# A change to a kernel

A Trainium2 kernel in Tile. Each change is traced through the code before it is run; then its result is given, and at the end why.

## The inputs

From the reference program:

~~~python
D_MODEL = 1024
BATCH = 1
SEQ = 1024
DEPTH = 1
N_ATTN_HEADS = 4
ATTN_HEAD_DIM = 64
ATTN_V_DIM = 2 * ATTN_HEAD_DIM
ATTN_QK_WIDTH = N_ATTN_HEADS * 2 * ATTN_HEAD_DIM
ATTN_WIDTH = N_ATTN_HEADS * ATTN_V_DIM
ROPE_THETA = 10000.0
Q_BLOCK = 128
CONV_WIDTH = 512
CONV_SIZE = 3
PEER_HEADS = 8
PEER_N_KEYS = 128
PEER_N_EXPERTS = PEER_N_KEYS * PEER_N_KEYS
PEER_HALF_DIM = 128
PEER_TOPK = 16
TOKEN_CHUNK = 128
NORM_EPS = 1e-6
IN_SIZES = (ATTN_QK_WIDTH, ATTN_QK_WIDTH, ATTN_WIDTH, CONV_WIDTH, CONV_WIDTH, CONV_WIDTH, D_MODEL, D_MODEL)
IN_WIDTH = 2 * ATTN_QK_WIDTH + ATTN_WIDTH + 3 * CONV_WIDTH + 2 * D_MODEL
kernel_name = "hybrid_diffattn_shortconv_peer_block"
_drawn_inputs = setup_inputs
def setup_inputs(seed: int = 0) -> dict:
    key = jax.random.key(seed)
    ks = jax.random.split(key, 20)
    f32 = jnp.float32
    n = lambda k, shape, sc: jax.random.normal(k, shape, f32) * sc
    return {
        "x": n(ks[0], (BATCH, SEQ, D_MODEL), 1.0),
        "attn_norm_w": 1.0 + n(ks[1], (DEPTH, D_MODEL), 0.01),
        "w_in": n(ks[2], (DEPTH, D_MODEL, IN_WIDTH), D_MODEL ** -0.5),
        "lambda_q1": n(ks[3], (DEPTH, ATTN_HEAD_DIM), 0.1),
        "lambda_k1": n(ks[4], (DEPTH, ATTN_HEAD_DIM), 0.1),
        "lambda_q2": n(ks[5], (DEPTH, ATTN_HEAD_DIM), 0.1),
        "lambda_k2": n(ks[6], (DEPTH, ATTN_HEAD_DIM), 0.1),
        "subln_w": 1.0 + n(ks[7], (DEPTH, ATTN_V_DIM), 0.01),
        "conv_w": n(ks[8], (DEPTH, CONV_SIZE, CONV_WIDTH), CONV_SIZE ** -0.5),
        "w_proj_attn": n(ks[9], (DEPTH, ATTN_WIDTH, D_MODEL), ATTN_WIDTH ** -0.5),
        "w_proj_conv": n(ks[10], (DEPTH, CONV_WIDTH, D_MODEL), CONV_WIDTH ** -0.5),
        "w_out": n(ks[11], (DEPTH, D_MODEL, D_MODEL), D_MODEL ** -0.5),
        "ffn_norm_w": 1.0 + n(ks[12], (DEPTH, D_MODEL), 0.01),
        "w_query": n(ks[13], (DEPTH, D_MODEL, PEER_HEADS * 2 * PEER_HALF_DIM), D_MODEL ** -0.5),
        "sub_keys": n(ks[14], (DEPTH, PEER_HEADS, 2, PEER_N_KEYS, PEER_HALF_DIM), PEER_HALF_DIM ** -0.5),
        "expert_u": n(ks[15], (DEPTH, PEER_N_EXPERTS, D_MODEL), D_MODEL ** -0.5),
        "expert_v": n(ks[16], (DEPTH, PEER_N_EXPERTS, D_MODEL), PEER_HEADS ** -0.5),
        "final_norm_w": 1.0 + n(ks[17], (D_MODEL,), 0.01),
    }
def setup_inputs(seed=0):
    import zlib
    import numpy as np
    out = dict(_drawn_inputs(seed))
    spreads = {}
    factors = {'attn_norm_w': 2.833,
     'lambda_q1': 12.741,
     'lambda_q2': 64.0,
     'subln_w': 40.488,
     'ffn_norm_w': 28.192,
     'final_norm_w': 33.034,
     'lambda_k1': 3.14}
    for name, (base, spread) in spreads.items():
        noise = np.random.default_rng([zlib.crc32(name.encode()), seed]).standard_normal(out[name].shape)
        drawn = base * np.exp(spread * noise) if base else spread * noise
        out[name] = __import__('jax').numpy.asarray(drawn.astype(out[name].dtype))
    for name, factor in factors.items():
        out[name] = (out[name] * factor).astype(out[name].dtype)
    return out
~~~

## The kernel

This version passes the check below. Parts that the changes do not touch are left out, as marked.

~~~python
from contextlib import ExitStack
import numpy as np
import concourse.bass as bass
import concourse.tile as tile
from concourse import mybir
from concourse._compat import with_exitstack
from concourse.masks import make_identity
F32 = mybir.dt.float32
BF16 = mybir.dt.bfloat16
F32R = mybir.dt.float32r
I32 = mybir.dt.int32
U32 = mybir.dt.uint32
AF = mybir.ActivationFunctionType
ALU = mybir.AluOpType
AX = mybir.AxisListType
PSUM = bass.MemoryType.PSUM
P = 128
S = 1024
D = 1024
NT = S // P
KD = D // P
GROUPS = ((0, 2), (2, 4), (6, 2))
DENSE = 1
GB = GROUPS[DENSE][1] * P
NB = GROUPS[DENSE][1]
B0 = GROUPS[DENSE][0]
ATILES = [t for g, (t0, n) in enumerate(GROUPS) if g != DENSE for t in range(t0, t0 + n)]
NH = 4
DH = 64
HM = 2 * NH
CW = 512
CT = CW // P
PH = 8
NK = 128
TOPK = 16
EPS = 1e-6
LAMBDA_INIT = 0.2
NEG = -3.0e38
KB = 2
NE = PH * TOPK
UVT = 5
# ... lines 42 to 50 stand in the diff
POOL_EVERY = (2, 2, 4, 4)
W_HOW = "pava"
TLS = True
ATT = ((8, 2), (6, 2), (4, 1))
@with_exitstack
def block_kernel(ctx, tc, x, wqkv, wcols, wpr, wo, wq, skT, uv, uT, an_w, fn_w, fin_w, sub_w,
                 conv_w, lq1, lk1, lq2, lk2, cosT, sinT, out):
    nc = tc.nc
    V, A, PL, PE, SP = nc.vector, nc.scalar, nc.gpsimd, nc.tensor, nc.sync
    left, right = ExitStack(), ExitStack()
    ctx.callback(left.close)
    ctx.callback(right.close)
    def pool(name, bufs=1, stack=None, **kw):
        return (stack or left).enter_context(tc.tile_pool(name=name, bufs=bufs, **kw))
    def rpool(name, bufs=1, stack=None):
        return (stack or right).enter_context(tc.tile_pool(name=name, bufs=bufs, side="right"))
    def pspool(name, bufs, stack):
        return pool(name, bufs, stack, space=PSUM)
    const = pool("const")
    tiny = pool("tiny", 4)
    idxp = pool("idxp", len(ATILES))
    dram = pool("dram", space=bass.MemoryType.DRAM)
    h_d = dram.tile([S, D], F32, name="h_d")
    hn_d = dram.tile([S, D], F32, name="hn_d")
    sc_d = dram.tile([S, 2 * PH * NK], F32, name="sc_d")
    xT_d = dram.tile([P, KD, S], F32, name="xT_d")
    kT_d = dram.tile([NH, P, 2, S], F32, name="kT_d")
    v_d = dram.tile([NH, P, NT, P], F32, name="v_d")
    hnT_d = dram.tile([P, KD, GB], F32, name="hnT_d")
# ... lines 80 to 84 left out
    iota = const.tile([P, NK], F32, name="iota")
    PL.iota(iota, pattern=[[1, NK]], base=0, channel_multiplier=0, allow_small_or_imprecise_dtypes=True)
    nlam = const.tile([P, 1], F32, name="nlam")
    def rows_bcast(pl, src, n, name):
        t = pl.tile([P, n], F32, name=name)
        SP.dma_start(out=t, in_=bass.AP(tensor=src.tensor, offset=src.offset, ap=[[0, P], [1, n]]))
        return t
    with ExitStack() as st:
# ... lines 93 to 96 left out
        for i in range(2):
            V.scalar_tensor_tensor(ltmp, lv[2 * i], 1.0, lv[2 * i + 1], op0=ALU.mult, op1=ALU.mult,
                                   accum_out=lsum[:, i:i + 1])
# ... lines 100 to 103 left out
    pro = ExitStack()
# ... lines 105 to 107 left out
    SP.dma_start(out=subw, in_=sub_w)
    V.tensor_scalar(subw, subw, 0.5 * (1.0 - LAMBDA_INIT), None, op0=ALU.mult)
    cw_t = pcon.tile([P, CT, 3], F32, name="cw_t")
    SP.dma_start(out=cw_t, in_=conv_w)
    cos_t = pcon.tile([P, NT, DH], F32, name="cos_t")
    SP.dma_start(out=cos_t, in_=cosT.rearrange("(n p) d -> p n d", p=P))
    sin_t = pcon.tile([P, NT, DH], F32, name="sin_t")
    SP.dma_start(out=sin_t, in_=sinT.rearrange("(n p) d -> p n d", p=P))
    halo = pcon.tile([P, len(GROUPS), KD, 2], F32, name="halo")
    zedge = pcon.tile([P, CT, 1], F32, name="zedge")
    ps = {}
    gens = []
    def start(gen, us):
        gens.append([gen, us, us])
        return gens[-1]
    def tick(us):
        for g in list(gens):
            g[1] -= us
            while g in gens and g[1] <= 0:
                g[1] += g[2]
                if next(g[0], "end") == "end":
                    gens.remove(g)
    def drain(g):
        if g in gens:
            gens.remove(g)
            for _ in g[0]:
                pass
# ... lines 135 to 140 left out
    def norm_rows(src, w_b, dst, junk, tag):
        ss = tiny.tile([P, 1], F32, name=f"ss_{tag}", tag=f"ss_{tag}")
        A.activation(junk, src, AF.Square, accum_out=ss)
        r = rstd_of(ss, D, 1, tag)
        V.scalar_tensor_tensor(dst, src, r, w_b, op0=ALU.mult, op1=ALU.mult)
    def four_transposes(dst, srcs):
        pt = ps['g'].tile([P, 4, P], F32, name="pt", tag="g")
        for k, s in enumerate(srcs):
            PE.transpose(out=pt[:, k, :], in_=s, identity=ident)
        A.copy(out=dst, in_=pt)
        tick(0.25)
    def transposes(src, dst, t0):
        for k0 in range(0, KD, 4):
            four_transposes(dst[:, k0:k0 + 4, t0:t0 + P],
                            [src[:, (k0 + k) * P:(k0 + k + 1) * P] for k in range(4)])
    def unit(wp, src, c):
        t = wp.tile([P, 2048], F32, name="w", tag="w")
        SP.dma_start(out=t, in_=src)
        return t.rearrange("p (k c) -> p k c", c=c)
    def units_k(wp, src, n):
        u = [unit(wp, src[n, i], 512) for i in range(2)]
        return [u[k // 4][:, k % 4, :] for k in range(KD)]
    def gemm(pd, lhs, rhs, us=0.853):
        n = len(lhs)
        for i in range(n):
            PE.matmul(pd, lhsT=lhs[i], rhs=rhs[i], start=i == 0, stop=i == n - 1)
        tick(us * n)
    def kts(t, sl):
        return [t[:, k, sl] for k in range(t.shape[1])]
    def row(wk, name):
        return wk.tile([P, D], F32, name=name, tag="row")
    def half(wk, name, n=512):
        return wk.tile([P, n], F32, name=name, tag="half")
    def rope(wk, pq, c, s):
        n = DH // 2
        pv = pq.rearrange("p (h d) -> p h d", d=DH)
        a, b = (half(wk, f"rope_{i}", pq.shape[1]) for i in "ab")
        av, bv = (t.rearrange("p (h d) -> p h d", d=DH) for t in (a, b))
        if len(c.shape) == 4:
            pv, av, bv = (t.rearrange("p (i m) d -> p i m d", m=2) for t in (pv, av, bv))
        V.tensor_tensor(out=av, in0=pv, in1=c, op=ALU.mult)
        V.tensor_tensor(out=bv[..., :n], in0=pv[..., n:], in1=s[..., :n], op=ALU.mult)
        V.tensor_tensor(out=bv[..., n:], in0=pv[..., :n], in1=s[..., n:], op=ALU.mult)
        V.tensor_add(a, a, b)
        return a.rearrange("p (h d) -> p h d", d=DH)
    def hm_transposes(st, dst):
        for h0 in range(0, st.shape[1], 4):
            four_transposes(dst[:, h0:h0 + 4, :],
                            [st[:, h0 + k].rearrange("p a d -> p (a d)") for k in range(4)])
    def stacked(wk, name, n=HM):
        t = wk.tile([P, D], F32R, name=name, tag="row")[:, :n * 2 * DH]
        return t.rearrange("p (h a d) -> p h a d", a=2, d=DH)
    def keys_values(xA):
        with ExitStack() as st:
            ps["g"] = pspool("ps_kv", 8, st)
# ... lines 196 to 294 stand in the diff
            wk = pool("convw", 5, stack=st)
            for ct in range(CT):
                if ct % 2 == 0:
                    wb, wc, wx = (unit(wring, wcols[2 * j + ct // 2], 256) for j in range(3))
                cs = slice((ct % 2) * P, (ct % 2 + 1) * P)
                z = wk.tile([P, n + 2], F32, name="z", tag="z", bufs=2)
                pc = ps['g'].tile([P, n], F32, name="pc", tag="g")
                gemm(pc, kts(wc, cs), allk)
                c = half(wk, "c", n)
                A.copy(out=c, in_=pc)
                px = ps['g'].tile([P, n], F32, name="px", tag="g")
                gemm(px, kts(wx, cs), allk)
                V.tensor_mul(z[:, 1:n + 1], px, c)
                if g == 0:
                    V.memset(z[:, 0:1], 0.0)
                else:
                    V.tensor_copy(out=z[:, 0:1], in_=zedge[:, ct, :])
                if g < len(GROUPS) - 1:
                    ph = ps['g'].tile([P, 4], F32, name="ph", tag="g")
                    for j, w in enumerate((wc, wx)):
                        gemm(ph[:, 2 * j:2 * j + 2], kts(w, cs), kts(halo[:, g], slice(0, 2)), 0.1)
                    hh = tiny.tile([P, 4], F32, name="hh", tag="hh")
                    V.tensor_copy(out=hh, in_=ph)
# ... lines 318 to 321 left out
                y = half(wk, "y", n)
                V.tensor_scalar(y, z[:, 0:n], cw_t[:, ct, 0:1], None, op0=ALU.mult)
                V.scalar_tensor_tensor(y, z[:, 1:n + 1], cw_t[:, ct, 1:2], y, op0=ALU.mult, op1=ALU.add)
                V.scalar_tensor_tensor(y, z[:, 2:n + 2], cw_t[:, ct, 2:3], y, op0=ALU.mult, op1=ALU.add)
                pb = ps['g'].tile([P, n], F32, name="pb", tag="g")
                gemm(pb, kts(wb, cs), allk)
                V.scalar_tensor_tensor(uTc[:, ct, :], pb, 0.5, y, op0=ALU.mult, op1=ALU.mult)
    def merge(n, wring, xT, j, src, mT):
        allk = kts(xT, slice(0, n))
        with ExitStack() as st:
            wk = pool("mrgw", 3, stack=st)
            for dt in range(KD):
                if dt % 4 == 0:
                    wp = unit(wring, wpr[j, dt // 4], 512)
                if dt % 2 == 0:
                    wg = unit(wring, wcols[6 + 4 * j + dt // 2], 256)
                pg = ps['g'].tile([P, n], F32, name="pg", tag="g")
                gemm(pg, kts(wg, slice((dt % 2) * P, (dt % 2 + 1) * P)), allk)
                sg = half(wk, "sg", n)
                A.activation(sg, pg, AF.Tanh, scale=0.5)
                py = ps['g'].tile([P, n], F32, name="py", tag="g")
                gemm(py, kts(wp, slice((dt % 4) * P, (dt % 4 + 1) * P)), kts(src, slice(0, n)))
                dst = mT[:, dt, :] if j == 1 else sg
                V.scalar_tensor_tensor(dst, sg, 1.0, py, op0=ALU.add, op1=ALU.mult)
                if j == 0:
                    PL.tensor_add(mT[:, dt, :], mT[:, dt, :], sg)
    def mix(t0, nt, keep_hn, wring, mT, hnT):
        with ExitStack() as st:
            wk = pool("mixw", 6, stack=st)
            fn_b = rows_bcast(pool("mixn", stack=st), fn_w, D, "fn_b")
            xts = []
            for i in range(nt):
# ... lines 354 to 364 stand in the diff
                        SP.dma_start(out=h_d[tt * P:(tt + 1) * P, :], in_=xt)
                        hn = row(wk, "hn")
# ... lines 367 to 397 stand in the diff
        V.max_index(out=i16[:, 0:8], in_max=v16[:, 0:8], in_values=vals)
        V.match_replace(out=tmp, in_to_replace=v16[:, 0:8], in_values=vals, imm_value=NEG)
        V.max(out=v16[:, 8:16], in_=tmp)
        V.max_index(out=i16[:, 8:16], in_max=v16[:, 8:16], in_values=tmp)
    def select_gen(small, tt, ev, gw):
        hh = PH // 2
        sh = [P, hh, TOPK, TOPK]
        s3 = [P, hh, TOPK]
        t = small
        for a in range(2):
            sc = t([P, PH, NK], F32, "sc")
            SP.dma_start(out=sc, in_=sc_d[tt * P:(tt + 1) * P, a * PH * NK:(a + 1) * PH * NK]
                         .rearrange("p (h c) -> p h c", c=NK))
            sv, si = t([P, PH, TOPK], F32, "sv"), t([P, PH, TOPK], U32, "si")
            for hp in range(PH):
                top16(t, sc[:, hp, :], NK, sv[:, hp, :], si[:, hp, :])
                yield
            sf = t([P, PH, TOPK], F32, "sf")
            V.tensor_copy(out=sf, in_=si)
            svv = sv.rearrange("p (h q) k -> p h q k", q=2)
            sfv = sf.rearrange("p (h q) k -> p h q k", q=2)
            tv, ti = t(s3, F32, "tv"), t(s3, U32, "ti")
            cd = t(sh, F32, "cd")
            V.tensor_tensor(out=cd, in0=svv[:, :, 0, :].unsqueeze(3).broadcast_to(sh),
                            in1=svv[:, :, 1, :].unsqueeze(2).broadcast_to(sh), op=ALU.add)
            yield
            for h in range(hh):
                top16(t, cd[:, h].rearrange("p a b -> p (a b)"), TOPK * TOPK, tv[:, h, :], ti[:, h, :])
                yield
            for j, (op, n) in enumerate(((ALU.logical_shift_right, 4), (ALU.bitwise_and, 15))):
                pi, pf = t(s3, U32, "pi"), t(s3, F32, "pf")
                V.tensor_scalar(pi, ti, n, None, op0=op)
                V.tensor_copy(out=pf, in_=pi)
                oh = t(sh, F32, "cd")
                V.tensor_tensor(out=oh, in0=pf.unsqueeze(3).broadcast_to(sh),
                                in1=iota[:, :TOPK].unsqueeze(1).unsqueeze(1).broadcast_to(sh), op=ALU.is_equal)
                PL.tensor_tensor(out=oh, in0=oh, in1=sfv[:, :, j, :].unsqueeze(2).broadcast_to(sh), op=ALU.mult)
                V.tensor_reduce(out=ev[j][:, a * 64:(a + 1) * 64].rearrange("p (h k) -> p h k", k=TOPK), in_=oh,
                                axis=AX.X, op=ALU.add)
                yield
            dv = t(s3, F32, "dv")
            V.tensor_tensor(out=dv, in0=tv, in1=tv[:, :, 0:1].broadcast_to(s3), op=ALU.subtract)
            A.activation(tv, dv, AF.Exp)
            zz = t([P, hh], F32, "zz")
            V.tensor_reduce(out=zz, in_=tv, axis=AX.X, op=ALU.add)
            V.reciprocal(out=zz, in_=zz)
            V.tensor_tensor(out=gw[:, a * 64:(a + 1) * 64].rearrange("p (h k) -> p h k", k=TOPK), in0=tv,
                            in1=zz.unsqueeze(2).broadcast_to(s3), op=ALU.mult)
            yield
    def experts_of(small):
        return [small([P, NE], F32, f"e{j}") for j in range(2)]
    def arena(gat):
        free = [gat.tile([P, 2 * D], F32, name="uvt", tag="uvt", bufs=UVT) for _ in range(2)]
        used, made = [0, 0], {}
        def t(shape, dt, name):
            if name not in made:
                n = int(np.prod(shape[1:]))
                b = next(b for b in range(2) if used[b] + n <= 2 * D)
                made[name] = free[b][:, used[b]:used[b] + n]
                used[b] += n
            v = made[name].bitcast(dt)
            names = "abcd"[:len(shape) - 1]
            if len(names) == 1:
                return v
            return v.rearrange(f"p ({' '.join(names)}) -> p {' '.join(names)}",
                               **{x: k for x, k in zip(names, shape[1:])})
        return t
    def select_a(gat, tiles):
        for tt in tiles:
            idx = idxp.tile([P, NE], I32, name="idx", tag="idx")
            gw = idxp.tile([P, NE], F32, name="gw", tag="gw")
            t = arena(gat)
            ev = experts_of(t)
# ... lines 471 to 485 stand in the diff
            for b in range(P // WT):
                buf = wf.tile([P, NK, WT], F32, name="wbuf", tag="wbuf", bufs=1)
                for q in range(0, WT, WQ):
# ... lines 489 to 496 stand in the diff
                        if how == "a":
                            A.activation(o1[:, t, :], iota, AF.Abs, bias=n1[:, tk])
                            A.activation(o1[:, t, :], o1[:, t, :], AF.Relu, scale=nw[:, tk], bias=w[:, tk])
# ... lines 500 to 513 stand in the diff
                yield
            tt, idx, gw = sels[c]
            hn = gat.tile([P, D], F32, name="hng", tag="hng")
            SP.dma_start(out=hn, in_=hn_d[tt * P:(tt + 1) * P, :])
            acc = gat.tile([P, D], F32, name="acc", tag="acc")
            SP.dma_start(out=acc, in_=h_d[tt * P:(tt + 1) * P, :])
# ... lines 520 to 567 stand in the diff
            merge(n, wring, xT, 1, uTc, mT)
# ... lines 569 to 598 stand in the diff
    hp = pool("hp")
    hacc = hp.tile([P, NB, D], F32, name="hacc")
    SP.dma_start(out=hacc, in_=h_d[B0 * P:B0 * P + GB, :].rearrange("(i p) d -> p i d", p=P))
    hh = hp.tile([P, KD, GB], F32R, name="hnh")
    hl = hp.tile([P, KD, GB], F32R, name="hnl")
    with ExitStack() as st:
        hr = pool("hr", 4, stack=st)
        for k in range(0, KD, 2):
            t = hr.tile([P, 2, GB], F32, name="hraw", tag="hraw")
            SP.dma_start(out=t, in_=hnT_d[:, k:k + 2, :])
# ... lines 609 to 615 stand in the diff
        A.copy(out=hi, in_=t)
        lo = dn.tile(shape, F32R, name=f"{tag}l", tag=f"{tag}l", bufs=bufs)
        eng.tensor_sub(lo, t, hi.bitcast(F32))
        return hi, lo
    def passes(ps, lhs, rhs, first, last):
        n = len(lhs)
        for k in range(n):
            for j, (a, b) in enumerate(((0, 0), (0, 1), (1, 0))):
                PE.matmul(ps, lhsT=lhs[k][a], rhs=rhs[k][b],
                          start=first and k == 0 and j == 0, stop=last and k == n - 1 and j == 2)
        tick(0.213 * 3 * n)
    wts = {}
    def expert_in(i):
        b = i // BLK
        if i % BLK == 0:
            wts[b] = dn.tile([P, GB // WT, BLK, WT], F32, name="wt", tag="wt", bufs=1)
            SP.dma_start(out=wts[b], in_=w_d[:, :, i:i + BLK, :].rearrange("c p i t -> p c i t"))
        ur = dn.tile([P, D], F32, name="ur", tag="ur", bufs=2)
        SP.dma_start(out=ur, in_=uT[i])
        u = split(ur, "uh", 2, [P, D], PL)
        z = ps_z.tile([P, GB], F32, name="z", tag="z")
        passes(z, [(u[0][:, k * P:(k + 1) * P], u[1][:, k * P:(k + 1) * P]) for k in range(KD)],
               [(hh[:, k, :], hl[:, k, :]) for k in range(KD)], True, True)
        p = dn.tile([P, GB], F32, name="pr", tag="pr", bufs=1)
        A.activation(p, z, AF.Gelu)
        V.tensor_mul(p.rearrange("p (c t) -> p c t", t=WT), p.rearrange("p (c t) -> p c t", t=WT),
                     wts[b][:, :, i % BLK, :])
        return split(p, "ph", 5, [P, GB], V)
    def expert_v(i):
        vr = dn.tile([P, D], F32, name="vr", tag="vr", bufs=2)
        SP.dma_start(out=vr, in_=uv[i * P:(i + 1) * P, D:])
        return split(vr, "vh", 4, [P, D], V)
    def expert_out(pv, vv):
        for t in range(NB):
            for hf in range(2):
                ds = slice(hf * 512, (hf + 1) * 512)
                ps = ps_v.tile([P, 512], F32, name="pout", tag="v")
# ... lines 653 to 655 left out
    pv, vv = [], []
    for i in range(NK):
        pv.append(expert_in(i))
        if i % BLK == 0 and i:
            expert_out(pv[:BLK], vv)
            pv, vv = pv[BLK:], []
        vv.append(expert_v(i))
    expert_out(pv, vv)
    drain(gather)
# ... lines 665 to 667 left out
        SP.dma_start(out=out[(B0 + t) * P:(B0 + t + 1) * P, :], in_=y)
# ... lines 669 to 678 left out
def kernel(**inputs):
# ... lines 680 to 708 left out
    args = [nc.dram_tensor(k, v.shape, mybir.dt.from_np(v.dtype), kind="ExternalInput").ap() for k, v in arrays.items()]
    args.append(nc.dram_tensor("out_0", (S, D), F32, kind="ExternalOutput").ap())
# ... lines 711 to 714 left out
~~~

## The check

Each version is built for the chip and then run in the instruction-level simulator with its race detector on. The run must end, and the outputs must be finite and agree with the reference within bounds. A version can fail by a data race, a semaphore race, a deadlock, NaN or inf, wrong values, a read of memory that it has not written, or a refusal by the build. The simulator fills memory that was never written with NaN and refuses most reads of bytes that still belong to an earlier tile. Tile gives a tile its slot at its first write; tiles of one tag take their slots in the order in which the code first writes them, while other ready work may be reordered; a deadlock over slots is found when the kernel is built.

## Change 1, to the kernel above

~~~diff
--- before.py
+++ after.py
@@ -42,9 +42,9 @@
 BLK = 4
 WT = 32
 WQ = 8
-GATHER_B = 5.9
-GATHER_A = 8.0
-GATHER_DENSE = 10.4
+GATHER_PRO = (0, 2.4, 4.0)
+GATHER_ATT = 10.0
+GATHER_DENSE = 5.2
 SEL_STEP = 1.5
 W_STEP = 2.6
 LATER = 0
@@ -196,99 +196,165 @@
             wk = pool("kvw", 10, stack=st)
             wp = pool("kvwt", 4, stack=st)
             an_b = rows_bcast(pool("kvn", stack=st), an_w, D, "an_b")
-            wkk = units_k(wp, wqkv, 1)
-            wv = units_k(wp, wqkv, 2)
-            for tt in range(NT):
+            def x_norm(tt):
+                xt = wk.tile([P, D], F32, name="xt", tag="xt", bufs=3)
+                SP.dma_start(out=xt, in_=x[tt * P:(tt + 1) * P, :])
+                xn = row(wk, "xn")
+                norm_rows(xt, an_b, xn, xn, "x")
+                return xn
+            def x_transposes(tt, xn):
                 if tt < GROUPS[0][1]:
                     dst, t0 = xA, tt * P
                 else:
                     dst, t0 = row(wk, "xTs").rearrange("p (k t) -> p k t", t=P), 0
-                xt = row(wk, "xt")
-                SP.dma_start(out=xt, in_=x[tt * P:(tt + 1) * P, :])
-                xn = row(wk, "xn")
-                norm_rows(xt, an_b, xn, xn, "x")
                 transposes(xn, dst, t0)
                 if tt >= GROUPS[0][1]:
-                    SP.dma_start(out=xT_d[:, :, tt * P:(tt + 1) * P], in_=dst)
+                    PL.dma_start(out=xT_d[:, :, tt * P:(tt + 1) * P], in_=dst)
                 for g, (g0, _) in enumerate(GROUPS[1:]):
                     if tt == g0:
                         V.tensor_copy(out=halo[:, g], in_=dst[:, :, 0:2])
-                lhs = kts(dst, slice(t0, t0 + P))
-                pk = ps['g'].tile([P, HM * DH], F32, name="pk", tag="g")
+                return kts(dst, slice(t0, t0 + P))
+            xn = x_norm(0)
+            wkk = units_k(wp, wqkv, 1)
+            wv = units_k(wp, wqkv, 2)
+            lhs = x_transposes(0, xn)
+            for tt in range(NT):
+                pk = ps["g"].tile([P, HM * DH], F32, name="pk", tag="g")
                 gemm(pk, lhs, wkk)
+                if tt < NT - 1:
+                    xn = x_norm(tt + 1)
+                pv = ps["g"].tile([P, NH * P], F32, name="pv", tag="g")
+                gemm(pv, lhs, wv)
                 bc = [t[:, tt, :].unsqueeze(1).broadcast_to([P, HM, DH]) for t in (cos_t, sin_t)]
                 kr = rope(wk, pk, *bc)
                 kst = stacked(wk, "kst")
                 A.copy(out=kst[:, :, 0, :], in_=kr)
                 V.tensor_sub(kst[:, :, 1, :], kr, kst[:, :, 0, :].bitcast(F32))
+                if tt < NT - 1:
+                    lhs = x_transposes(tt + 1, xn)
                 kt = row(wk, "kt").rearrange("p (h t) -> p h t", t=P)
                 hm_transposes(kst.bitcast(F32), kt)
-                pv = ps['g'].tile([P, NH * P], F32, name="pv", tag="g")
-                gemm(pv, lhs, wv)
                 vt = half(wk, "vt").rearrange("p (h e) -> p h e", e=P)
                 A.copy(out=vt, in_=pv.rearrange("p (h e) -> p h e", e=P))
                 for h in range(NH):
-                    SP.dma_start(out=kT_d[h, :, :, tt * P:(tt + 1) * P], in_=kt[:, 2 * h:2 * h + 2, :])
-                SP.dma_start(out=v_d.rearrange("h p n e -> p h n e")[:, :, tt, :], in_=vt)
+                    PL.dma_start(out=kT_d[h, :, :, tt * P:(tt + 1) * P], in_=kt[:, 2 * h:2 * h + 2, :])
+                PL.dma_start(out=v_d.rearrange("h p n e -> p h n e")[:, :, tt, :], in_=vt)
     def attention(t0, nt, wring, xT, aT, rows, kvb):
         n = nt * P
         with ExitStack() as st:
             wk = pool("attw", rows, stack=st)
-            qp = pool("attq", 1, stack=st)
+            hk = pool("atth", 4, stack=st)
+            qp = pool("attq", 2, stack=st)
             kvp = pool("attkv", kvb, stack=st)
             w = units_k(wring, wqkv, 0)
             bc = [t[:, t0:t0 + nt, :].unsqueeze(2).broadcast_to([P, nt, 2, DH]) for t in (cos_t, sin_t)]
-            for h in range(NH):
-                kT = kvp.tile([P, 2, S], F32R, name="kT", tag="kT")
-                PL.dma_start(out=kT, in_=kT_d[h])
-                vk = kvp.tile([P, NT, P], F32, name="vk", tag="vk")
-                SP.dma_start(out=vk, in_=v_d[h])
-                pq = ps['g'].tile([P, n], F32, name="pq", tag="g")
+            def load_k(h):
+                if h < NH and h not in kTs:
+                    kTs[h] = kvp.tile([P, 2, S], F32R, name="kT", tag="kT")
+                    PL.dma_start(out=kTs[h], in_=kT_d[h])
+            def load_v(h):
+                if h < NH and h not in vks:
+                    vks[h] = kvp.tile([P, NT, P], F32, name="vk", tag="vk")
+                    SP.dma_start(out=vks[h], in_=v_d[h])
+            def queries(h):
+                pq = ps["g"].tile([P, n], F32, name="pq", tag="g")
                 for i in range(nt):
                     gemm(pq[:, i * P:(i + 1) * P], kts(xT, slice(i * P, (i + 1) * P)),
                          [u[:, h * P:(h + 1) * P] for u in w], 0.213)
-                qr = rope(wk, pq, *bc)
+                    if i < nt - 1:
+                        yield
+                qr = rope(hk, pq, *bc)
                 qh, ql = stacked(wk, "qh", 2 * nt), stacked(wk, "ql", 2 * nt)
                 A.activation(qh, qr.unsqueeze(2).broadcast_to([P, 2 * nt, 2, DH]), AF.Copy, scale=DH ** -0.5)
                 for d in range(2):
                     V.scalar_tensor_tensor(ql[:, :, d, :], qr, DH ** -0.5, qh[:, :, d, :].bitcast(F32),
                                            op0=ALU.mult, op1=ALU.subtract)
+                yield
                 qT = qp.tile([P, 2, 2 * nt, P], F32R, name="qT", tag="qT")
                 for j, s in enumerate((qh, ql)):
                     hm_transposes(s.bitcast(F32), qT[:, j])
-                at = half(wk, "at", n).rearrange("p (i e) -> p i e", e=P)
-                ss = tiny.tile([P, nt], F32, name="ss_a", tag="ss_a")
-                for i in range(nt):
-                    pm, rz = [], tiny.tile([P, 2], F32, name="rz", tag="rz")
-                    zs = tiny.tile([P, 2], F32, name="zs", tag="zs")
-                    for m in range(2):
-                        pss = ps['s'].tile([P, S], F32, name="ps", tag="s")
-                        for hf in range(2):
-                            for j in range(2):
-                                PE.matmul(pss[:, hf * 512:(hf + 1) * 512], lhsT=qT[:, j, 2 * i + m, :],
-                                          rhs=kT[:, m, hf * 512:(hf + 1) * 512], start=j == 0, stop=j == 1)
-                        tick(0.853)
-                        nm = tiny.tile([P, 1], F32, name="nm", tag="nm")
-                        V.tensor_reduce(out=nm, in_=pss, axis=AX.X, op=ALU.max, negate=True)
-                        p = row(wk, f"p{m}")
-                        A.activation(p, pss, AF.Exp, bias=nm, accum_out=zs[:, m:m + 1])
-                        pm.append(p)
-                    V.reciprocal(out=rz, in_=zs)
-                    V.scalar_tensor_tensor(rz[:, 1:2], rz[:, 1:2], nlam, zs[:, 0:1], op0=ALU.mult, op1=ALU.mult)
-                    V.scalar_tensor_tensor(pm[0], pm[1], rz[:, 1:2], pm[0], op0=ALU.mult, op1=ALU.add)
-                    dT = row(wk, "dT").rearrange("p (k t) -> p k t", t=P)
-                    transposes(pm[0], dT, 0)
-                    po = ps['g'].tile([P, P], F32, name="po", tag="g")
-                    gemm(po, kts(dT, slice(0, P)), kts(vk, slice(0, P)), 0.213)
-                    A.activation(at[:, i, :], po, AF.Copy, scale=rz[:, 0:1])
-                    jk = tiny.tile([P, P], F32, name="jk", tag="jk", bufs=1)
-                    A.activation(jk, at[:, i, :], AF.Square, accum_out=ss[:, i:i + 1])
+                qs[h] = qT
+            def scores_of(h, i):
+                pss = []
+                for m in range(2):
+                    pt = ps["s"].tile([P, S], F32, name="ps", tag="s")
+                    for hf in range(2):
+                        for j in range(2):
+                            PE.matmul(pt[:, hf * 512:(hf + 1) * 512], lhsT=qs[h][:, j, 2 * i + m, :],
+                                      rhs=kTs[h][:, m, hf * 512:(hf + 1) * 512], start=j == 0, stop=j == 1)
+                    tick(0.853)
+                    pss.append(pt)
+                return pss
+            def exps(pss):
+                zs = tiny.tile([P, 2], F32, name="zs", tag="zs")
+                pm = []
+                for m in range(2):
+                    nm = tiny.tile([P, 1], F32, name="nm", tag="nm")
+                    V.tensor_reduce(out=nm, in_=pss[m], axis=AX.X, op=ALU.max, negate=True)
+                    p = row(wk, f"p{m}")
+                    A.activation(p, pss[m], AF.Exp, bias=nm, accum_out=zs[:, m:m + 1])
+                    pm.append(p)
+                return pm, zs
+            def difference(pm, zs):
+                rz = tiny.tile([P, 2], F32, name="rz", tag="rz")
+                V.reciprocal(out=rz, in_=zs)
+                V.scalar_tensor_tensor(rz[:, 1:2], rz[:, 1:2], nlam, zs[:, 0:1], op0=ALU.mult, op1=ALU.mult)
+                V.scalar_tensor_tensor(pm[0], pm[1], rz[:, 1:2], pm[0], op0=ALU.mult, op1=ALU.add)
+                return rz
+            def head_out(h):
+                at, ss = ats[h]
                 r = rstd_of(ss, P, nt, "a")
                 V.tensor_mul(at, at, r.unsqueeze(2).broadcast_to([P, nt, P]))
-                pt = ps['g'].tile([P, n], F32, name="pt", tag="g")
+                yield
+                pt = ps["g"].tile([P, n], F32, name="pt", tag="g")
                 for i in range(nt):
                     PE.transpose(out=pt[:, i * P:(i + 1) * P], in_=at[:, i, :], identity=ident)
                 A.activation(aT[:, h, :], pt, AF.Copy, scale=subw)
+            qs, kTs, vks, ats, side = {}, {}, {}, {}, []
+            load_k(0)
+            load_v(0)
+            def side_step():
+                while side:
+                    if next(side[0], "end") != "end":
+                        return
+                    side.pop(0)
+            for _ in queries(0):
+                pass
+            seq = [(h, i) for h in range(NH) for i in range(nt)]
+            pm, zs = exps(scores_of(0, 0))
+            for k, (h, i) in enumerate(seq):
+                if i == 0:
+                    at = half(hk, "at", n).rearrange("p (i e) -> p i e", e=P)
+                    ats[h] = at, tiny.tile([P, nt], F32, name="ss_a", tag="ss_a")
+                    if h + 1 < NH:
+                        if kvb > 1:
+                            load_k(h + 1)
+                            load_v(h + 1)
+                        side.append(queries(h + 1))
+                at, ss = ats[h]
+                p0 = pm[0]
+                rz = difference(pm, zs)
+                if nt == 2 or i == nt - 1:
+                    while h + 1 < NH and h + 1 not in qs and i == nt - 1:
+                        side_step()
+                if i == nt - 1:
+                    load_k(h + 1)
+                pss = scores_of(*seq[k + 1]) if k + 1 < len(seq) else None
+                dT = row(wk, "dT").rearrange("p (k t) -> p k t", t=P)
+                transposes(p0, dT, 0)
+                if pss:
+                    pm, zs = exps(pss)
+                side_step()
+                po = ps["g"].tile([P, P], F32, name="po", tag="g")
+                gemm(po, kts(dT, slice(0, P)), kts(vks[h], slice(0, P)), 0.213)
+                A.activation(at[:, i, :], po, AF.Copy, scale=rz[:, 0:1])
+                jk = tiny.tile([P, P], F32, name="jk", tag="jk", bufs=1)
+                A.activation(jk, at[:, i, :], AF.Square, accum_out=ss[:, i:i + 1])
+                if i == nt - 1:
+                    load_v(h + 1)
+                    side.append(head_out(h))
+            while side:
+                side_step()
     def conv(g, n, wring, xT, uTc):
         allk = kts(xT, slice(0, n))
         with ExitStack() as st:
@@ -354,11 +420,12 @@
                 tt = t0 + i
                 xts.append(row(wk, "xt2"))
                 SP.dma_start(out=xts[i], in_=x[tt * P:(tt + 1) * P, :])
+            later = []
             for j in range(2):
                 w = units_k(wring, wo, j)
                 for i in range(nt):
                     tt, xt = t0 + i, xts[i]
-                    ph = ps['g'].tile([P, 512], F32, name="ph2", tag="g")
+                    ph = ps["g"].tile([P, 512], F32, name="ph2", tag="g")
                     gemm(ph, kts(mT, slice(i * P, (i + 1) * P)), w)
                     V.tensor_add(xt[:, j * 512:(j + 1) * 512], ph, xt[:, j * 512:(j + 1) * 512])
                     if j == 1:
@@ -367,31 +434,39 @@
                         norm_rows(xt, fn_b, hn, hn, "h")
                         if keep_hn:
                             SP.dma_start(out=hn_d[tt * P:(tt + 1) * P, :], in_=hn)
-                        transposes(hn, hnT, i * P)
-    def scores(t0, nt, wring, hnT):
+                        if later:
+                            transposes(*later.pop(0))
+                        later.append((hn, hnT, i * P))
+            transposes(*later.pop(0))
+    def scores(t0, nt, wring, hnT, sk, done):
         with ExitStack() as st:
             wk = pool("scow", 4, stack=st)
-            sk = pool("scok", stack=st).tile([P, 2 * PH, NK], F32, name="sk")
-            SP.dma_start(out=sk, in_=skT)
             n = 2 * P
+            def finish(q, dst, hp):
+                pc = ps["g"].tile([P, 2, NK], F32, name="pcs", tag="g")
+                for i in range(2):
+                    PE.matmul(pc[:, i, :], lhsT=q[:, i * P:(i + 1) * P], rhs=sk[:, hp, :], start=True, stop=True)
+                tick(0.427)
+                s = half(wk, "scs", n).rearrange("p (i c) -> p i c", c=NK)
+                A.copy(out=s, in_=pc)
+                A.dma_start(out=dst[:, :, hp * NK:(hp + 1) * NK], in_=s)
             for i0 in range(0, nt, 2):
+                later = []
                 r0 = (t0 + i0) * P
                 dst = sc_d[r0:r0 + n, :].rearrange("(i p) c -> p i c", p=P)
                 for hp in range(2 * PH):
                     if hp % 2 == 0:
                         w = unit(wring, wq[hp // 2], 256)
-                    pq = ps['g'].tile([P, n], F32, name="pq2", tag="g")
+                    pq = ps["g"].tile([P, n], F32, name="pq2", tag="g")
                     gemm(pq, kts(w, slice((hp % 2) * P, (hp % 2 + 1) * P)),
                          kts(hnT, slice(i0 * P, i0 * P + n)), 0.427)
                     q = half(wk, "qp", n)
                     A.copy(out=q, in_=pq)
-                    pc = ps['g'].tile([P, 2, NK], F32, name="pcs", tag="g")
-                    for i in range(2):
-                        PE.matmul(pc[:, i, :], lhsT=q[:, i * P:(i + 1) * P], rhs=sk[:, hp, :], start=True, stop=True)
-                    tick(0.427)
-                    s = half(wk, "scs", n).rearrange("p (i c) -> p i c", c=NK)
-                    A.copy(out=s, in_=pc)
-                    SP.dma_start(out=dst[:, :, hp * NK:(hp + 1) * NK], in_=s)
+                    if later:
+                        finish(*later.pop(0))
+                    later.append((q, dst, hp))
+                finish(*later.pop(0))
+                done(i0)
     def top16(small, vals, n, v16, i16):
         tmp = small([P, n], F32, f"tk{n}")
         V.max(out=v16[:, 0:8], in_=vals)
@@ -471,15 +546,31 @@
             yield from select_gen(t, tt, ev, gw)
             V.scalar_tensor_tensor(idx, ev[0], float(NK), ev[1], op0=ALU.mult, op1=ALU.add)
             sels.append((tt, idx, gw))
-    def weights_gen(small, wf):
+    chosen, sels, ready = [], [], set()
+    state = {}
+    def select_b(t):
         for c in range(NB):
-            ev = experts_of(small)
-            gw = small([P, NE], F32, "gwB")
-            yield from select_gen(small, B0 + c, ev, gw)
-            pt = ps['w'].tile([P, 4, P], F32, name="ptw", tag="w")
-            for j, s in enumerate((*ev, gw)):
+            tt = B0 + c
+            while tt not in ready:
+                yield
+            ev = [state["wfe"].tile([P, NE], F32, name=f"e{j}", tag=f"e{j}", bufs=2) for j in range(3)]
+            yield from select_gen(t, tt, ev[:2], ev[2])
+            chosen.append(ev)
+    def weights_gen(wf):
+        later = []
+        def finish(buf, q, o1, o2):
+            for t in range(0, WQ, 4):
+                pw = ps["w"].tile([P, 4, NK], F32, name="pw", tag="w")
+                for u in range(4):
+                    PE.matmul(pw[:, u, :], lhsT=o2[:, t + u, :], rhs=o1[:, t + u, :], start=True, stop=True)
+                A.copy(out=buf[:, :, q + t:q + t + 4], in_=pw.rearrange("p t i -> p i t"))
+        for c in range(NB):
+            while c >= len(chosen):
+                yield
+            pt = ps["w"].tile([P, 4, P], F32, name="ptw", tag="w")
+            for j, s in enumerate(chosen[c]):
                 PE.transpose(out=pt[:, j, :], in_=s, identity=ident)
-            tr = wf.tile([P, 5, P], F32, name="tr", tag="tr", bufs=1)
+            tr = wf.tile([P, 5, P], F32, name="tr", tag="tr", bufs=2)
             A.copy(out=tr[:, 0:3, :], in_=pt[:, 0:3, :])
             A.activation(tr[:, 3:5, :], pt[:, 0:3:2, :], AF.Copy, scale=-1.0)
             i1, i2, w, n1, nw = (tr[:, j, :] for j in range(5))
@@ -489,8 +580,6 @@
                     t0 = b * WT + q
                     o1 = wf.tile([P, WQ, NK], F32, name="o1", tag="o1")
                     o2 = wf.tile([P, WQ, NK], F32, name="o2", tag="o2")
-                    V.tensor_tensor(out=o2, in0=i2[:, t0:t0 + WQ].unsqueeze(2).broadcast_to([P, WQ, NK]),
-                                    in1=iota.unsqueeze(1).broadcast_to([P, WQ, NK]), op=ALU.is_equal)
                     for t in range(WQ):
                         tk = slice(t0 + t, t0 + t + 1)
                         how = W_HOW[t % len(W_HOW)]
@@ -500,14 +589,14 @@
                         else:
                             e = V if how == "v" else PL
                             e.tensor_scalar(o1[:, t, :], iota, i1[:, tk], w[:, tk], op0=ALU.is_equal, op1=ALU.mult)
-                    for t in range(0, WQ, 4):
-                        pw = ps['w'].tile([P, 4, NK], F32, name="pw", tag="w")
-                        for u in range(4):
-                            PE.matmul(pw[:, u, :], lhsT=o2[:, t + u, :], rhs=o1[:, t + u, :], start=True, stop=True)
-                        A.copy(out=buf[:, :, q + t:q + t + 4], in_=pw.rearrange("p t i -> p i t"))
+                    V.tensor_tensor(out=o2, in0=i2[:, t0:t0 + WQ].unsqueeze(2).broadcast_to([P, WQ, NK]),
+                                    in1=iota.unsqueeze(1).broadcast_to([P, WQ, NK]), op=ALU.is_equal)
+                    if later:
+                        finish(*later.pop(0))
+                    later.append((buf, q, o1, o2))
                     yield
+                finish(*later.pop(0))
                 SP.dma_start(out=w_d[c * (P // WT) + b], in_=buf)
-    sels = []
     def gather_gen(gat):
         for c in range(len(ATILES)):
             while c >= len(sels):
@@ -520,48 +609,66 @@
             junk = gat.tile([P, D], BF16, name="junk", tag="junk")
             acc2 = gat.tile([P, D], F32, name="acc2", tag="acc2")
             PL.memset(acc2, 0.0)
-            for kb in range(0, NE, KB):
-                zt = tiny.tile([P, KB], F32, name="zt", tag="zt")
+            steps = NE // KB
+            pend = None
+            for n in range(steps + 1):
                 tiles = []
-                for k in range(KB):
+                for k in range(KB if n < steps else 0):
                     t = gat.tile([P, 2 * D], F32, name="uvt", tag="uvt", bufs=UVT)
                     PL.indirect_dma_start(out=t[:], out_offset=None, in_=uv,
-                                          in_offset=bass.IndirectOffsetOnAxis(ap=idx[:, kb + k:kb + k + 1], axis=0))
+                                          in_offset=bass.IndirectOffsetOnAxis(
+                                              ap=idx[:, n * KB + k:n * KB + k + 1], axis=0))
                     tiles.append(t)
-                with tc.high_priority(offset=-LATER):
+                if pend:
+                    kb = (n - 1) * KB
+                    zt = tiny.tile([P, KB], F32, name="zt", tag="zt")
                     for k in range(KB):
-                        V.scalar_tensor_tensor(junk, tiles[k][:, 0:D], 1.0, hn, op0=ALU.mult, op1=ALU.mult,
+                        V.scalar_tensor_tensor(junk, pend[k][:, 0:D], 1.0, hn, op0=ALU.mult, op1=ALU.mult,
                                                accum_out=zt[:, k:k + 1])
                     wt = tiny.tile([P, KB], F32, name="wt", tag="wt")
                     A.activation(wt, zt, AF.Gelu)
+                    yield
                     V.tensor_mul(wt, wt, gw[:, kb:kb + KB])
                     for k in range(KB):
-                        vv = tiles[k][:, D:2 * D]
+                        vv = pend[k][:, D:2 * D]
                         if (kb + k) % POOL_EVERY[c] == 0:
                             A.activation(vv, vv, AF.Copy, scale=wt[:, k:k + 1])
                             PL.tensor_add(acc2, acc2, vv)
                         else:
                             V.scalar_tensor_tensor(acc, vv, wt[:, k:k + 1], acc, op0=ALU.mult, op1=ALU.add)
-                yield
+                    yield
+                pend = tiles
             V.tensor_add(acc, acc, acc2)
             norm_rows(acc, fin_b, acc, junk, "o")
             SP.dma_start(out=out[tt * P:(tt + 1) * P, :], in_=acc)
-    gather = sel = None
-    selst = ExitStack()
+    gather = sel = wgt = None
+    selst, wfs = ExitStack(), ExitStack()
     ctx.push(selst)
+    ctx.push(wfs)
+    xbs = pro.enter_context(ExitStack())
+    xTB = pool("xTB", stack=xbs).tile([P, KD, GB], F32, name="xTB")
+    def pace(us):
+        if gather:
+            gather[1] = min(gather[1], us)
+            gather[2] = us
     for g, (t0, nt) in enumerate(GROUPS):
         n = nt * P
         with ExitStack() as st:
             wring = pool(f"wring{g}", 3, stack=st)
             grp = pool(f"grp{g}", stack=st)
-            xT = grp.tile([P, KD, n], F32, name="xT", tag="actT")
+            if g == DENSE:
+                xT = hnT = xTB
+            else:
+                xT = grp.tile([P, KD, n], F32, name="xT", tag="actT")
             if g == 0:
                 keys_values(xT)
+                SP.dma_start(out=xTB, in_=xT_d[:, :, B0 * P:B0 * P + GB])
+            elif g != DENSE:
+                SP.dma_start(out=xT, in_=xT_d[:, :, t0 * P:t0 * P + n])
             ps["g"], ps["s"] = pspool(f"ps_g{g}", 4 if g < 2 else 2, st), pspool(f"ps_s{g}", 2, st)
             if g == 2:
                 ps["w"] = pspool("ps_w", 2, st)
-            if g:
-                SP.dma_start(out=xT, in_=xT_d[:, :, t0 * P:t0 * P + n])
+                wgt = start(weights_gen(rpool("wf", 2, stack=wfs)), W_STEP)
             uTc = grp.tile([P, CT, n], F32, name="uTc", tag="au")
             conv(g, n, wring, xT, uTc)
             mT = grp.tile([P, KD, n], F32, name="mT", tag="mT")
@@ -569,30 +676,41 @@
             if g == 1:
                 drain(sel)
             aT = grp.tile([P, NH, n], F32, name="aT", tag="au")
+            pace(GATHER_ATT)
             attention(t0, nt, wring, xT, aT, *ATT[g])
+            pace(GATHER_PRO[g])
             merge(n, wring, xT, 0, aT, mT)
-            hnT = grp.tile([P, KD, n], F32, name="hnT", tag="actT")
+            if g != DENSE:
+                hnT = grp.tile([P, KD, n], F32, name="hnT", tag="actT")
+            sk = pool("scok", stack=st).tile([P, 2 * PH, NK], F32, name="sk")
+            SP.dma_start(out=sk, in_=skT)
             mix(t0, nt, g != DENSE, wring, mT, hnT)
-            scores(t0, nt, wring, hnT)
+            def done(i0):
+                if g == 1:
+                    if i0 == 0:
+                        selp = rpool("selB", stack=selst)
+                        def small(shape, dt, name):
+                            return selp.tile(shape, dt, name=name, tag=name)
+                        state["wfe"] = rpool("wfe", stack=selst)
+                        state["sel"] = start(select_b(small), SEL_STEP)
+                    ready.update((t0 + i0, t0 + i0 + 1))
+            scores(t0, nt, wring, hnT, sk, done)
             if g == 2:
-                drain(sel)
+                drain(state["sel"])
+                drain(wgt)
                 wfs.close()
                 selst.close()
             if g == DENSE:
                 SP.dma_start(out=hnT_d, in_=hnT)
+        if g == DENSE:
+            xbs.close()
         if g == 0:
             gat = rpool("gat")
             fin_b = rows_bcast(gat, fin_w, D, "fin_b")
             sel = start(select_a(gat, range(t0, t0 + nt)), SEL_STEP)
-            gather = start(gather_gen(gat), GATHER_B)
+            gather = start(gather_gen(gat), GATHER_PRO[1])
         elif g == 1:
-            selp = rpool("selB", stack=selst)
-            def small(shape, dt, name):
-                return selp.tile(shape, dt, name=name, tag=name)
-            wfs = ExitStack()
-            ctx.push(wfs)
-            sel = start(weights_gen(small, rpool("wf", 2, stack=wfs)), W_STEP)
-            gather[2] = GATHER_A
+            pace(GATHER_PRO[2])
     pro.close()
     ps_z = pspool("ps_z", 2, left)
     ps_v = pspool("ps_v", 4, left)
@@ -609,7 +727,7 @@
             A.copy(out=hh[:, k:k + 2, :], in_=t)
             V.tensor_sub(hl[:, k:k + 2, :], t, hh[:, k:k + 2, :].bitcast(F32))
     sel = start(select_a(gat, range(GROUPS[2][0], NT)), SEL_STEP)
-    gather[2] = GATHER_DENSE
+    pace(GATHER_DENSE)
     dn = pool("dn")
     def split(t, tag, bufs, shape, eng):
         hi = dn.tile(shape, F32R, name=tag, tag=tag, bufs=bufs)
~~~

### Trace

1. The hunks, in order.
 - Constants: `GATHER_PRO` and `GATHER_ATT` replace `GATHER_B/A`, and `GATHER_DENSE` goes from 10.4 to 5.2; these are pacing numbers.
 - `keys_values`: split into `x_norm`/`x_transposes`; new tag `xt` with 3 slots; stores move to the Pool queue.
 - `attention`: new pool `atth` (4), `attq` 1→2, `queries`/`head_out` generators, scores one step ahead.
 - `mix`, `scores`: transposes and key products run one step late; `sk` comes in as an argument; stores go on ACT; `done(i0)` is called.
 - `select_b` is split from `weights_gen`; `wfe` holds e0..e2 with 2 slots each; `tr` 1→2; `finish` is delayed by one.
 - `gather_gen`: two batches of `uvt` in flight, plus an extra yield.
 - Group loop: `xTB` serves as `xT` and `hnT` of the dense group; `pace`; new stack `xbs`, and `wfs` is now created before the loop.

2. Names. `GATHER_A` and `GATHER_B` have no printed use left. `pace` does nothing while `gather` is None, so `GATHER_PRO[0] = 0` is never installed and `tick` cannot spin on a zero step. `state["wfe"]` is set in `done` just before `start(select_b(small), SEL_STEP)`. `sels`, `chosen` and `ready` are created before any generator runs.

3. `keys_values`. For tt=0, `x_norm(0)` and `x_transposes(0, xn)` precede the loop. Trip tt runs both gemms on `lhs` before `lhs = x_transposes(tt + 1, xn)` rebinds it; at tt=7 both guards are false. `pk` and `pv` hold 2 of 8 banks while transposes use others. `kT_d`, `v_d` and `xT_d` are DRAM tiles whose readers come later, so Tile orders them. The Pool stores are F32 to F32.

4. PSUM. Groups 0 and 1: 4 banks of `g` plus 2 tiles of `[P, S]` at 2 banks each, 8 in all. Group 2: 2 + 4 + 2 = 8. `ps_kv` with 8 closes inside `keys_values`.

5. Attention, group 2: nt=2, 4 row slots, kvb=1. `queries(0)` takes qh, ql; `exps(scores_of(0, 0))` takes p0, p1. At k=0, dT uses a slot freed by the query transposes, and `p0 = pm[0]` is saved before `pm` is rebound. The next pair takes ql's slot and p1's, dead after `difference`. `side_step` leaves `queries(1)` after its first gemm. At k=1 the `while h + 1 < NH and h + 1 not in qs` loop finishes it: p0, qh, ql and dT need 4 slots, and the older p1s and dT are dead. Is a strict rotation needed? With one, dT could land on the live p0; Tile takes slots from a free pool, so it gets a dead one. It closes.

6. kT with one slot: `load_k(h + 1)` at i=nt-1 follows all scores of head h and precedes `scores_of(*seq[k + 1])`, which reads it. `load_v(h + 1)` follows the last `po` gemm. With kvb=2, the load at i=0 reuses head h-1's slot, whose readers are all emitted.

7. `side` for nt=2, h=1: k=2 advances `head_out(0)` to its yield; at k=3 the while loop ends it, then completes `queries(2)`. For nt=4, h=1: k=4 starts `head_out`, k=5 ends it and does gemm 0, k=6 gemm 1, k=7 the rest. The final `while side` runs the last `head_out(3)`. `half` in `hk` holds at most at(h-1), at(h), a and b: 4 slots. With 2 `g` banks, `pq` is held across one yield while `po` uses the other; `pq` closes before two more are demanded.

8. `pq` shares one bank between slices, each gemm with its own start flag. The Trainium skill's PSUM page says a start clears bits, not data, over the bank; each slice's group is complete before the next starts, so no partial sum is lost.

9. `mix`, nt=4, 6 slots: four `xt2`, hn0, hn1. hn2 at i=2 needs xt0, finished by its store and norm. `later` holds exactly one entry at the end. `hnT` is `xTB` in the dense group: all reads of it as `xT` end with `merge(n, wring, xT, 0, aT, mT)`, so overwriting is an ordinary tracked hazard. `hnT_d` is stored from it before `xbs.close()`.

10. `scores`: q0, then q1, `finish(q0)`; 4 slots suffice. The last `finish` of each i0 precedes `done(i0)`, so `ready` names rows whose `sc_d` stores are already emitted.

11. `wfe` has 2 slots, yet `select_b` makes four sets. Could set 2 be written before set 0's transpose is emitted? Each tile costs 32 yields × 1.5 = 48 us. The second half of group 1's scores ticks 16 × (3.416 + 0.427) = 61 us, so set 0 is done and set 1 is under way when group 2 starts `weights_gen`. Its first step, 2.6 us in, transposes set 0, while set 2 starts about 35 us in. Set 1 is transposed after 16 more steps at about 44 us; set 3 starts at about 83 us. It closes.

12. `weights_gen`: two slots for o1/o2; `later` keeps one pair and `finish` frees it before the third. Each b has 4 q; the trailing `finish` fills the last 8 columns before the `w_d` store. The drains run `sel`, then `wgt`, before `wfs.close()` and `selst.close()`; the right side opened as gat, selB, wfe, wf, so closing is last-in first-out.

13. `uvt` has 5 slots. During overlap the arena holds 2 and the gather 4: six wanted. Take arena, g0, g1, g2; g3 waits. The reads of g0 and g1 come later in code but need no g3: two V products, Gelu, the mul, then g1 on V and g0 on A and Pool. Here the blocked first write of g3 holds back only later tiles of its tag and what depends on them, so this work proceeds and g3 gets g1's slot. If the arena's second tile is written at the mid-yield with one arena tile and four gather tiles live, the second half of the pending batch frees two likewise. The arena needs nothing from later gathers. No cycle appears.

14. Gather indices: n=0 loads rows 0,1 and computes nothing; n=1 loads 2,3 and consumes with kb=0; n=64 loads none and consumes kb=126. `idx[:, n*KB+k]` matches `gw[:, kb:kb+KB]`.

15. Space, group 1 attention in bytes: xTB 16384, wring 24576, au 8192, mT 16384, attw 24576, atth 8192, attq 16384, attkv 24576, gat 59392, idxp 4096, pcon about 4352, const about 1030: 208134. Group 2: 45056 + 40960 + gat 59392 + selB about 12576 + wfe 3072 + wf 37888 + 9478: about 208420. `tiny` adds perhaps 2.5 to 3 KB. The Trainium skill's SBUF page gives about 208 KiB, 212992 bytes. Both fit by one or two KiB; some allocations are in left-out lines, so the margin is not exact.

16. Weighing. No unwritten read, stale tile or lost value was found. The riskiest new access is the second `uvt` batch against the arena, closed by `pend`'s consumers depending on nothing newer. The narrow SBUF total is the remaining doubt, ahead of a slot deadlock. The forecast is a pass.

Verdict before the run: it passes the check (chance of passing: 75 in 100).

### Result

The version passed the check.

## Why change 1 passed

A near version deadlocked:

~~~text
DeadlockException: Deadlock detected!
Tile sc_6837 (needed by I-6838, InstDMACopy from kernel.py::484) is waiting for a slot of tag 'sc' (without tag= or offset=, a tile's tag is its name) of pool 'selB' (bufs=1); all of that tag's slots are held by sc_6712.
If the tiles on a line above must be live at the same time, raise bufs= for their tag or give some of them another tag.
  line 827, in kernel: with tile.TileContext(nc, schedule_with_timeline_sim=TLS) as tc:
~~~

From that version to this one:

~~~diff
--- before.py
+++ after.py
@@ -43,5 +43,5 @@
 WT = 32
 WQ = 8
-GATHER_PRO = (0, 3.0, 6.0)
+GATHER_PRO = (0, 2.4, 4.0)
 GATHER_ATT = 10.0
 GATHER_DENSE = 5.2
@@ -547,8 +547,11 @@
             V.scalar_tensor_tensor(idx, ev[0], float(NK), ev[1], op0=ALU.mult, op1=ALU.add)
             sels.append((tt, idx, gw))
-    chosen, sels = [], []
-    state = {"sel": []}
-    def select_b(t, tiles):
-        for tt in tiles:
+    chosen, sels, ready = [], [], set()
+    state = {}
+    def select_b(t):
+        for c in range(NB):
+            tt = B0 + c
+            while tt not in ready:
+                yield
             ev = [state["wfe"].tile([P, NE], F32, name=f"e{j}", tag=f"e{j}", bufs=2) for j in range(3)]
             yield from select_gen(t, tt, ev[:2], ev[2])
@@ -689,11 +692,10 @@
                         def small(shape, dt, name):
                             return selp.tile(shape, dt, name=name, tag=name)
-                        state["small"] = small
                         state["wfe"] = rpool("wfe", stack=selst)
-                    state["sel"].append(start(select_b(state["small"], range(t0 + i0, t0 + i0 + 2)), SEL_STEP))
+                        state["sel"] = start(select_b(small), SEL_STEP)
+                    ready.update((t0 + i0, t0 + i0 + 1))
             scores(t0, nt, wring, hnT, sk, done)
             if g == 2:
-                for x_ in state["sel"]:
-                    drain(x_)
+                drain(state["sel"])
                 drain(wgt)
                 wfs.close()
~~~

The place most likely to break is pool `selB`. `rpool("selB", stack=selst)` gives one slot per tag, and `small` uses the tile's name as its tag. So `sc`, `sv`, `cd`, the `top16` scratch and the rest each have one slot for all four dense tiles.

This is safe because a single `select_b(small)` walks `for c in range(NB)`. `yield from select_gen(...)` emits a tile's whole selection before the next tile asks for a slot. `while tt not in ready: yield` holds tiles B0+2 and B0+3 until `ready.update` runs, after their `sc_d` stores have been emitted.

The near version started a second `select_b` at the second `done`, on the same `state["small"]`. By the trace's pacing that is about 61 us after the first start, while the first generator needs 2 × 48 = 96 us. The two therefore interleaved inside one-slot tags. The message says `sc_6837` waits for a slot of `sc` in `selB` (bufs=1), held by `sc_6712`. Likely the selection that holds `sc_6712` still had uses whose other one-slot tags were queued behind the waiting one; the message does not name that pair.

The rule comes from the check's text and the message: tiles of one tag are first written in code order, and a held slot must be freed by work that does not wait behind the waiter.

On a chip. No chip run of this version is shown, and a pass in the simulator leaves that open.

The trace in hindsight. The forecast was right. Step 11 came nearest: its counts hold (32 yields × 1.5 = 48 us, 61 us, 35, 44 and 83 us) and it clears the two-slot `e` tags. It leaves the one-slot `selB` tags unexamined, and no other step tests them; step 10 covers only the `ready` order.

Step 9 is false in "hn2 at i=2 needs xt0": hn0's transposes are emitted at i=1, so hn0's slot can serve hn2 too. The conclusion stands.

Step 15 rested partly on left-out allocations and on "perhaps 2.5 to 3 KB" for `tiny`. The result settles the doubts that step 16 keeps, whether the space fits and whether the slots deadlock; step 13 itself had found no `uvt` cycle.

To carry over. When a generator draws from a pool with one slot per tag, check whether a second instance can start before the first has ended; here one generator gated by `ready` keeps the selections in sequence.
